# A change to a kernel

A Trainium2 kernel in Tile. Each change is traced through the code before it is run; then its result is given, and at the end why.

## The inputs

From the reference program:

~~~python
D_MODEL = 1024
BATCH = 1
SEQ = 256
DEPTH = 2
D_CONV = D_MODEL // 2
CONV_WIDTH = 31
D_SSM = D_MODEL // 2
SSM_GROUP = 16
N_SSM_GROUPS = D_SSM // SSM_GROUP
SSM_STATE = 64
N_DIR = 2
DT_MIN = 1e-3
DT_MAX = 1e-1
D_IN = 2 * D_CONV + D_SSM + 2 * D_MODEL
D_FF = ((8 * D_MODEL // 3 + 127) // 128) * 128
N_EXPERTS = 8
TOP_K = 2
N_DENSE = (DEPTH + 1) // 2
N_MOE = DEPTH // 2
RMS_EPS = 1e-6
LN_EPS = 1e-5
kernel_name = "hybrid_conv_s5_moe_encoder"
~~~

The reference program's inputs, by name, type and shape:

~~~text
x: float32 [1, 256, 1024]
norm_mix_g: float32 [2, 1024]
w_in: float32 [2, 1024, 3584]
conv_dw_w: float32 [2, 31, 512]
conv_dw_b: float32 [2, 512]
conv_ln_g: float32 [2, 512]
conv_ln_b: float32 [2, 512]
w_conv_proj: float32 [2, 512, 1024]
ssm_a_re: float32 [2, 2, 32, 64]
ssm_a_im: float32 [2, 2, 32, 64]
ssm_log_dt: float32 [2, 2, 32]
ssm_b_re: float32 [2, 32, 64, 16]
ssm_b_im: float32 [2, 32, 64, 16]
ssm_c_re: float32 [2, 2, 32, 16, 64]
ssm_c_im: float32 [2, 2, 32, 16, 64]
ssm_d: float32 [2, 512]
ssm_w_glu: float32 [2, 512, 512]
ssm_b_glu: float32 [2, 512]
w_ssm_proj: float32 [2, 512, 1024]
w_out: float32 [2, 1024, 1024]
norm_ffn_g: float32 [2, 1024]
ffn_w_gate: float32 [1, 1024, 2816]
ffn_w_up: float32 [1, 1024, 2816]
ffn_w_down: float32 [1, 2816, 1024]
router_w: float32 [1, 1024, 8]
router_b: float32 [1, 8]
moe_w_gate: float32 [1, 8, 1024, 2816]
moe_w_up: float32 [1, 8, 1024, 2816]
moe_w_down: float32 [1, 8, 2816, 1024]
final_norm_g: float32 [1024]
~~~

## The kernel

This version passes the check below. Parts that the changes do not touch are left out, as marked.

~~~python
import math
from contextlib import ExitStack
import numpy as np
import concourse.bass as bass
import concourse.tile as tile
from concourse import mybir
F32 = mybir.dt.float32
F32R = mybir.dt.float32r
I32 = mybir.dt.int32
U32 = mybir.dt.uint32
AF = mybir.ActivationFunctionType
ALU = mybir.AluOpType
PSUM = bass.MemoryType.PSUM
DRAM = bass.MemoryType.DRAM
T = 256
D = 1024
DC = 512
DIN = 3584
DFF = 2816
NE = 8
NG = 32
CW = 31
CAP = 128
NB = DFF // 256
NTB = 8
_COLS = []
def _cols():
    c, n = {}, 0
    for name, k in (("gmix", 8), ("gffn", 8), ("dww", 4 * CW), ("dwb", 4), ("lng", 4),
                    ("lnb", 4), ("bglu", 4), ("dskip", 4)):
        for l in range(2):
            c[name, l] = (n, k)
            n += k
    for name, k in (("gfin", 8), ("rw", 64), ("rb", 8), ("are", 64), ("aim", 64), ("ldt", 64)):
        c[name] = (n, k)
        n += k
    return c, n
COLS, NPAR = _cols()
class Body:
    def __init__(self, tc, a, out, dbg=None, cap=CAP):
        self.tc, self.nc, self.a, self.out = tc, tc.nc, a, out
        self.dbg = dbg or {}
        self.cap = cap
    def dump(self, name, ap):
        if name in self.dbg:
            self.nc.gpsimd.dma_start(self.dbg[name], ap)
    def col(self, *key):
        n, k = COLS[key if len(key) > 1 else key[0]]
        return self.par[:, n:n + k]
    def tt(self, out, a, b, op):
        return self.nc.vector.tensor_tensor(out, a, b, op=op)
    def mul(self, out, a, b):
        return self.tt(out, a, b, ALU.mult)
    def add(self, out, a, b):
        return self.tt(out, a, b, ALU.add)
    def sub(self, out, a, b):
        return self.tt(out, a, b, ALU.subtract)
    def stt(self, out, a, s, b, op0, op1):
        return self.nc.vector.scalar_tensor_tensor(out, a, s, b, op0=op0, op1=op1)
    def split(self, raw, n):
        h = self.hlp.tile([128, n], F32R, name="wh")
        lo = self.hlp.tile([128, n], F32R, name="wl")
        self.nc.scalar.activation(h, raw, AF.Copy)
        self.sub(lo, raw, h.bitcast(F32))
        return h, lo
    def unit(self, w, k0, nk, f0, nf):
        raw = self.rawp.tile([128, nk * nf], F32, name="raw")
        self.nc.sync.dma_start(
            raw.rearrange("p (k f) -> p k f", k=nk),
            w[k0 * 128:(k0 + nk) * 128, f0:f0 + nf].rearrange("(k p) f -> p k f", p=128))
        h, lo = self.split(raw, nk * nf)
        return h.rearrange("p (k f) -> p k f", k=nk), lo.rearrange("p (k f) -> p k f", k=nk)
    def raw_unit(self, w, k0, nk, f0, nf):
        raw = self.rawp.tile([128, nk, nf], F32, name="raw")
        self.nc.sync.dma_start(raw, w[k0 * 128:(k0 + nk) * 128, f0:f0 + nf].rearrange("(k p) f -> p k f", p=128))
        return raw
    def mm(self, out, l, r, start, stop, **kw):
        return self.nc.tensor.matmul(out, l, r, start=start, stop=stop, **kw)
    def mm3(self, out, wh, wl, xh, xl, start, stop, **kw):
        self.mm(out, wh, xh, start, False, **kw)
        self.mm(out, wh, xl, False, False, **kw)
        self.mm(out, wl, xh, False, stop, **kw)
    def tr(self, out, in_):
        return self.nc.tensor.transpose(out, in_, self.ident)
    def rsqrt(self, y, v, n):
        nc = self.nc
        sp = self.smallp
        t = sp.tile([128, 4], F32, name="rs_t")[:, :n]
        ti = sp.tile([128, 4], I32, name="rs_i")[:, :n]
        nc.vector.tensor_scalar(ti, v.bitcast(I32), 1, None, op0=ALU.logical_shift_right)
        nc.vector.tensor_scalar(y.bitcast(I32), ti, -1, 0x5F3759DF, op0=ALU.mult, op1=ALU.add)
        for _ in range(3):
            self.mul(t, y, y)
            self.stt(t, t, -0.5, v, ALU.mult, ALU.mult)
            self.stt(y, t, 1.5, y, ALU.add, ALU.mult)
    def bcast_tok(self, rs, name, bufs=1):
        ps = self.misc()
        for b in range(2):
            self.tr(ps[:, b * 128:(b + 1) * 128], rs[:, b:b + 1].to_broadcast([128, 128]))
        out = self.smallp.tile([128, T], F32, name=name, bufs=bufs)
        self.nc.scalar.copy(out, ps[:, :T])
        return out
    def misc(self):
        return self.psm.tile([128, 512], F32, name="misc")
    def mix(self):
        return self.psx.tile([128, 512], F32, name="mix")
    def acc(self):
        return self.psa.tile([128, 512], F32, name="acc")
    def h4(self, name, shape, dt=F32):
        return self.h4p.tile(shape, dt, name=name, tag="h4")
    def tb(self, name, shape, dt=F32):
        return self.tbp.tile(shape, dt, name=name, tag="tb")
    def t2(self, name, shape, dt=F32):
        return self.t2p.tile(shape, dt, name=name, tag="t2")
    def c2(self, name, shape, dt=F32):
        return self.c2p.tile(shape, dt, name=name, tag="c2")
    def slot(self, name, shape, dt=F32):
        return self.sp.tile(shape, dt, name=name, tag="slot")
    def tok_sum(self, tiles):
        ps = self.misc()
        n = len(tiles)
        for k, t in enumerate(tiles):
            self.mm(ps[0:1, :T], self.ones, t, k == 0, k == n - 1)
        row = self.smallp.tile([1, T], F32, name="row", bufs=1)
        self.nc.scalar.copy(row, ps[0:1, :T])
        ps = self.misc()
        for b in range(2):
            self.nc.tensor.transpose(ps[:, b:b + 1], row[:, b * 128:(b + 1) * 128], self.ident[0:1, 0:1])
        return ps[:, :2]
    def rms(self, g):
        nc = self.nc
        x = self.x
        hh = self.hp.tile([128, 8, T], F32R, name="hh")
        hl = self.hp.tile([128, 8, T], F32R, name="hl")
        for k in range(8):
            nc.scalar.activation(hh[:, k], x[:, k], AF.Copy, scale=g[:, k:k + 1])
            self.stt(hl[:, k], x[:, k], g[:, k:k + 1], hh[:, k].bitcast(F32), ALU.mult, ALU.subtract)
        return (hh, hl) + self.rms_stat()
    def rms_stat(self):
        nc = self.nc
        x = self.x
        tiles = []
# ... lines 143 to 147 left out
        v = self.smallp.tile([128, 2], F32, name="rms_v")
        nc.vector.tensor_scalar(v, ss, 1.0 / D, 1e-6, op0=ALU.mult, op1=ALU.add)
        rs = self.smallp.tile([128, 2], F32, name="rms_s")
        self.rsqrt(rs, v, 2)
        return rs, self.bcast_tok(rs, "rstdb", 2)
    def consts(self):
        nc, cp = self.nc, self.cp
        self.par = cp.tile([128, NPAR], F32, name="par")
        nc.scalar.dma_start(self.par, self.a["par"])
        self.x = cp.tile([128, 8, T], F32, name="x")
        xs = self.a["xt"].rearrange("(k p) t -> p k t", p=128)
        for i in range(2):
            nc.sync.dma_start(self.x[:, 4 * i:4 * i + 4], xs[:, 4 * i:4 * i + 4])
        ji = self.smallp.tile([128, 128], I32, name="ji", bufs=1)
        nc.gpsimd.iota(ji, pattern=[[1, 128]], base=0, channel_multiplier=-1)
        self.ident = cp.tile([128, 128], F32, name="ident")
        nc.vector.tensor_scalar(self.ident, ji, 0, None, op0=ALU.is_equal)
        self.ones = cp.tile([128, 1], F32, name="ones")
        nc.vector.memset(self.ones, 1.0)
        self.dwh = cp.tile([128, 2, 4 * CW], F32, name="dwh")
        n0, k0 = COLS["dww", 0]
        nc.vector.tensor_scalar(self.dwh.rearrange("p l k -> p (l k)"), self.par[:, n0:n0 + 2 * k0],
                                0.5, None, op0=ALU.mult)
        self.bgh = cp.tile([128, 8], F32, name="bgh")
        n0, k0 = COLS["bglu", 0]
        nc.vector.tensor_scalar(self.bgh, self.par[:, n0:n0 + 8], 0.5, None, op0=ALU.mult)
    def ssm_powers(self):
# ... lines 175 to 177 left out
        def t(name, w=64):
            n[0] += w
            return buf[:, n[0] - w:n[0]]
        are, aim, ldt = self.col("are"), self.col("aim"), self.col("ldt")
# ... lines 182 to 190 left out
        c2 = float(np.float32(int((2 * math.pi - c1) * 2 ** 21) / 2 ** 21))
# ... lines 192 to 201 left out
        pw = self.setp2.tile([128, 2, 9, 2, NG], F32, name="pw")
        self.pw = pw
        def v(x):
            return x.rearrange("p (l g) -> p l g", l=2)
# ... lines 206 to 210 left out
        q = self.setp2.tile([128, 2, 2, NG], F32, name="q")
        self.q = q
        nre, den, d2, t1, t2 = t("nre"), t("den"), t("d2"), t("t1"), t("t2")
        nc.vector.tensor_scalar(v(nre), a1r, -1.0, None, op0=ALU.add)
        self.mul(den, are, are)
        self.mul(d2, aim, aim)
# ... lines 217 to 238 left out
    def power_table(self, l, spec, m0, m1):
        nc = self.nc
        pw = self.pw[:, l]
        out = []
        tab = self.tb("tab", [128, 2, NG, 2, 8])
        for i, cols in enumerate(spec):
            for j, (plane, sign) in enumerate(cols):
                for h in range(2):
                    ps = slice(64 * h, 64 * h + 64)
                    src = pw[ps, :, plane, :].rearrange("p m g -> p g m")[:, :, (m0, m1)[h]]
                    if sign < 0:
                        nc.scalar.mul(tab[ps, i, :, j], src, -1.0)
                    else:
                        nc.gpsimd.tensor_copy(tab[ps, i, :, j], src)
        return tab
    def table(self, out, g0, ca, cb, tab, op):
        gs = slice(g0, g0 + 4)
        tmp = self.tb("tmp", [128, 4, 2, 128])
        def big(x):
            return x.rearrange("p g r (m c) -> p g (r m) c", c=16)
        def cc(x):
            return x[:, gs][:, :, None, :].to_broadcast([128, 4, 16, 16])
        def pp(i):
            return tab[:, i, gs].rearrange("p g r m -> p g (r m)")[:, :, :, None].to_broadcast([128, 4, 16, 16])
        self.mul(big(out), cc(ca), pp(0))
        self.mul(big(tmp), cc(cb), pp(1))
        self.tt(out, out, tmp, op)
    def ssm_prep_in(self, l):
        nc = self.nc
        b = self.tb("b", [128, 2, NG, 16])
        nc.scalar.dma_start(b, self.a["bc"][l, 0].rearrange("p (v g c) -> p v g c", v=2, g=NG))
        pw = self.pw[:, l]
        a8 = self.ap.tile([128, 2, 2, NG], F32, name="a8", bufs=2)
        for i in range(2):
            nc.gpsimd.tensor_copy(a8[:, 0, i], pw[:, 8, 0])
        nc.scalar.mul(a8[:, 1, 0], pw[:, 8, 1], -1.0)
        nc.gpsimd.tensor_copy(a8[:, 1, 1], pw[:, 8, 1])
        pb = self.power_table(l, (((0, 1), (1, 1)), ((1, -1), (0, 1))), slice(0, 8), slice(7, None, -1))
        return b, a8, pb
    def build_w1(self, b, pb, q):
        out = []
        for i in range(2):
            wt = self.tb("wt", [128, 4, 2, 128])
            w = self.tb("w", [128, 4, 2, 128])
            self.table(w, 8 * q + 4 * i, b[:, 0], b[:, 1], pb, ALU.add)
            for j in range(2):
                ps = self.misc()
                for k in range(4):
                    g, r = divmod(4 * j + k, 2)
                    self.tr(ps[:, k * 128:(k + 1) * 128], w[:, g, r])
                self.nc.scalar.copy(wt[:, 2 * j:2 * j + 2].rearrange("p g r m -> p (g r m)"), ps)
            out.append(wt)
        return out
    def ssm_prep_out(self, l):
        nc = self.nc
        c = self.tb("c", [128, 2, NG, 16])
        nc.scalar.dma_start(c, self.a["bc"][l, 1].rearrange("p (v g c) -> p v g c", v=2, g=NG))
        pt = self.power_table(l, (((0, 1), (1, -1)), ((1, 1), (0, 1))), slice(1, 9), slice(8, 0, -1))
        cp = self.tb("cp", [128, 2, NG, 16])
        cn = self.t2("cn", [128, NG, 16])
        c1 = self.t2("c1", [128, NG, 16])
        qr = self.q[:, l, 0][:, :, None].to_broadcast([128, NG, 16])
        qi = self.q[:, l, 1][:, :, None].to_broadcast([128, NG, 16])
        self.mul(c1, c[:, 1], qi)
        self.mul(cp[:, 0], c[:, 0], qr)
        self.sub(cp[:, 0], cp[:, 0], c1)
        c1 = self.t2("c1", [128, NG, 16])
        self.mul(c1, c[:, 1], qr)
        self.mul(cn, c[:, 0], qi)
        self.add(cp[:, 1], cn, c1)
        cm = self.t2("cm", [128, NG, 16])
        nc.scalar.mul(cm, cp[:, 1], -1.0)
        gd = [self.dp.tile([15, 16, 4, 2, 16], F32, name=f"gd{l}_{q}") for q in range(4)]
        return (cp, cm), pt, gd
    def build_t(self, b, cp, pt, gd, q):
        nc = self.nc
        cp, cm = cp
        tq = []
        for i in range(2):
            tq.append(self.tb("tq", [128, 4, 2, 128]))
            self.table(tq[i], 8 * q + 4 * i, cp[:, 0], cp[:, 1], pt, ALU.subtract)
        bd = self.t2("bd", [128, 8, 2, 2, 16])
        gs = slice(8 * q, 8 * q + 8)
        nc.gpsimd.memset(bd, 0.0)
        for h in range(2):
            ps = slice(64 * h, 64 * h + 64)
            for r in range(2):
                nc.gpsimd.tensor_copy(bd[ps, :, r, h], b[ps, r, gs])
        ps = self.misc()
        for s in range(2):
            for p in range(4):
                g = 4 * s + p
                for r in range(2):
                    self.mm(ps[32 * p:32 * p + 32, s * 128:(s + 1) * 128],
                            bd[:, g, r].rearrange("p h c -> p (h c)"), tq[s][:, p, r], r == 0, r == 1)
        for s in range(2):
            for p in range(4):
                g = 4 * s + p
                for r in range(2):
                    self.mm(ps[32 * p:32 * p + 16, 256 + s * 16:256 + (s + 1) * 16],
                            b[:, r, 8 * q + g], (cp[:, 0, 8 * q + g], cm[:, 8 * q + g])[r], r == 0, r == 1)
        gsb = self.t2("gsb", [128, 9, 2, 16])
        nc.scalar.copy(gsb[:, 1:9].rearrange("p m s c -> p s m c"),
                       ps[:, :256].rearrange("p (s m c) -> p s m c", s=2, m=8))
        for p in range(4):
            nc.scalar.copy(gsb[32 * p:32 * p + 16, 0].rearrange("p s c -> p (s c)"),
                           ps[32 * p:32 * p + 16, 256:288])
        for p in range(4):
            for eng, m0, n, r0, g0 in ((nc.gpsimd, 7, 8, 0, 0), (nc.scalar, 0, 7, 16, 2)):
                eng.dma_start(gd[m0:m0 + n, :, p].rearrange("m c s d -> c m (s d)"),
                              gsb[32 * p + r0:32 * p + r0 + 16, g0:g0 + n].rearrange("c m s d -> c m (s d)"))
        return tq
    def load_w3(self, gd):
        w = self.tb("w", [128, 8, 4, 2, 16])
        src = bass.AP(tensor=gd.tensor, offset=gd.offset, ap=[[128, 128], [2048, 8], [1, 128]])
        self.nc.gpsimd.dma_start(w.rearrange("p t a s c -> p t (a s c)"), src)
        return w
    def ssm_in(self, u, get_w1):
        nc = self.nc
        xx = self.h4("xx", [128, 4, 2, 8, 16])
        for q in range(4):
            nc.vector.transpose(xx[:, q].rearrange("p g j c -> p j g c"),
                                u[:, q].rearrange("p (k j) -> p j k", j=8)[:, ::-1])
        up = self.h4("up", [128, 8, 128])
        for i in range(2):
            ps = self.mix()
            for j in range(4):
                q, g2 = divmod(4 * i + j, 2)
                self.tr(ps[:, j * 128:(j + 1) * 128], xx[:, q, g2].rearrange("p j c -> p (j c)"))
            nc.scalar.copy(up[:, 4 * i:4 * i + 4].rearrange("p s m -> p (s m)"), ps)
        eb = self.slot("eb", [128, 32, 2, NG])
        for q in range(4):
            w1 = get_w1(q)
            ps = self.mix()
            for g2 in range(2):
                for p in range(4):
                    self.mm(ps[32 * p:32 * p + 32, g2 * 256:(g2 + 1) * 256],
                            up[:, 2 * q + g2, 32 * p:32 * p + 32],
                            w1[g2][:, p].rearrange("p r m -> p (r m)"), True, True)
            et = self.c2("et", [128, 2, 256])
            nc.scalar.copy(et.rearrange("p g m -> p (g m)"), ps)
            ps = self.mix()
            pv = ps.rearrange("p (r g m) -> p r g m", r=2, g=2)
            for r in range(2):
                for g2 in range(2):
                    self.tr(pv[:, r, g2], et[:, g2, r * 128:(r + 1) * 128])
            pk = ps.rearrange("p (r g k) -> p r g k", r=2, g=8)
            ev = eb[:, :, :, 8 * q:8 * q + 8].rearrange("p k r g -> p r g k")
            nc.scalar.copy(ev[0:64], pk[0:64])
            nc.scalar.copy(ev[64:128, :, :, ::-1], pk[64:128])
        return up, eb
    def ssm_scan(self, eb, a8):
        nc = self.nc
        for k in range(1, 31):
            p = self.smallp.tile([128, 2, NG], F32, name="sc_p")
            q = self.smallp.tile([128, 2, NG], F32, name="sc_q")
            self.mul(p, eb[:, k - 1], a8[:, 0])
            self.mul(q, eb[:, k - 1, ::-1], a8[:, 1])
            self.add(p, p, eb[:, k])
            self.add(eb[:, k], p, q)
        s2 = self.slot("s2", [128, 2, NG, 32])
        nc.gpsimd.memset(s2[0:64, :, :, 0:1], 0.0)
        nc.gpsimd.memset(s2[64:128, :, :, 31:32], 0.0)
        ev = eb.rearrange("p k r g -> p r g k")
        for r in range(2):
            nc.scalar.copy(s2[0:64, r, :, 1:32], ev[0:64, r, :, 0:31])
            nc.vector.tensor_copy(s2[64:128, r, :, 0:31], ev[64:128, r, :, 30::-1])
        return s2
    def ssm_out(self, l, u, up, s2, get_t):
        nc = self.nc
        y = self.h4("y", [128, 4, T])
        ds = self.col("dskip", l)
        for q in range(4):
            tq, w3 = get_t(q)
            ps = self.mix()
            for g2 in range(2):
                for p in range(4):
                    g = g2 * 4 + p
                    o = ps[32 * p:32 * p + 32, g2 * 128:(g2 + 1) * 128]
                    self.mm(o, s2[:, 0, 8 * q + g], tq[g2][:, p, 0], True, False)
                    self.mm(o, s2[:, 1, 8 * q + g], tq[g2][:, p, 1], False, False)
                    self.mm(o, up[:, 2 * q + g2, 32 * p:32 * p + 32], w3[:, :, p, g2], False, True)
            nc.vector.transpose(y[:, q].rearrange("p (k t) -> p t k", t=8),
                                ps[:, :256].rearrange("p (g t c) -> p t g c", g=2, t=8))
            self.stt(y[:, q], u[:, q], ds[:, q:q + 1], y[:, q], ALU.mult, ALU.add)
        return y
    def hl_small(self, pool, tag, v, n, scale=1.0):
        h = pool.tile([128, n, T], F32R, name="h", tag=tag)
        lo = pool.tile([128, n, T], F32R, name="lo", tag=tag)
        self.nc.scalar.activation(h, v, AF.Copy, scale=scale)
        if scale == 1.0:
            self.sub(lo, v, h.bitcast(F32))
        else:
            self.stt(lo, v, scale, h.bitcast(F32), ALU.mult, ALU.subtract)
        return h, lo
    def dense(self, ps, wh, wl, ah, al, n, f):
        s = slice(f * 128, f * 128 + 128)
        for k in range(n):
            self.mm3(ps, wh[:, k, s], wl[:, k, s], ah(k), al(k), k == 0, k == n - 1)
    def mixer(self, l):
        nc = self.nc
# ... lines 440 to 442 left out
        if l == 0:
            self.ssm_powers()
            b, a8, pb = self.ssm_prep_in(0)
        if plain:
            rs, rb = self.rms_stat()
            xn = self.hp.tile([128, 8, T], F32, name="hh")
            for k in range(8):
                self.stt(xn[:, k], self.x[:, k], g[:, k:k + 1], rb, ALU.mult, ALU.mult)
        else:
            hh, hl, rs, rb = self.rms(g)
            rb2 = rb[:, None, :].to_broadcast([128, 2, T])
        def z(f0):
            ps = self.acc()
            for f in range(2):
                o = ps[:, f * T:(f + 1) * T]
                if plain:
                    w = self.raw_unit(w_in, 0, 8, f0 + 128 * f, 128)
                    for k in range(8):
                        self.mm(o, w[:, k], xn[:, k], k == 0, k == 7)
                else:
                    wh, wl = self.unit(w_in, 0, 8, f0 + 128 * f, 128)
                    self.dense(o, wh, wl, lambda k: hh[:, k], lambda k: hl[:, k], 8, 0)
            return ps.rearrange("p (f t) -> p f t", f=2)
        def z_copy(out, f0):
            ps = z(f0)
            if plain:
                nc.scalar.copy(out, ps)
            else:
                self.mul(out, ps, rb2)
        def z_tanh(out, f0):
            ps = z(f0)
            if not plain:
                self.mul(out, ps, rb2)
                ps = out
            nc.scalar.activation(out, ps, AF.Tanh, scale=0.5)
        u = self.h4("u", [128, 4, T])
        for i in range(2):
            z_copy(u[:, 2 * i:2 * i + 2], 1024 + 256 * i)
        self.dump(f"u{l}", u)
        hc = self.hcp.tile([128, 4, T + 30], F32, name="hc")
        nc.gpsimd.memset(hc[:, :, 0:15], 0.0)
        nc.gpsimd.memset(hc[:, :, T + 15:], 0.0)
        for i in range(2):
            z_copy(hc[:, 2 * i:2 * i + 2, 15:15 + T], 256 * i)
        for i in range(2):
            s = slice(2 * i, 2 * i + 2)
            gt = self.c2("gt", [128, 2, T])
            z_tanh(gt, 512 + 256 * i)
            self.stt(hc[:, s, 15:15 + T], gt, 1.0, hc[:, s, 15:15 + T], ALU.add, ALU.mult)
        if l == 0:
            up, eb = self.ssm_in(u, lambda q: self.build_w1(b, pb, q))
            cp, pt, gd = self.ssm_prep_out(0)
        else:
            dw, dt, gd, a8 = self.parked
            up, eb = self.ssm_in(u, lambda q: self.fetch(dw[q]))
        self.dump(f"eb{l}", eb)
        def get_t(q):
            if l == 0:
                tq = self.build_t(b, cp, pt, gd[q], q)
            else:
                tq = self.fetch(dt[q])
            return tq, self.load_w3(gd[q])
        s2 = self.ssm_scan(eb, a8)
        y = self.ssm_out(l, u, up, s2, get_t)
        self.dump(f"y{l}", y)
        gates = []
        for bb in range(2):
            gate = []
            for i in range(4):
                if i % 2 == 0:
                    t = self.gtp.tile([128, 4, T], F32, name="gate")
                gate.append(t[:, 2 * (i % 2):2 * (i % 2) + 2])
                z_tanh(gate[i], 1536 + 1024 * bb + 256 * i)
            gates.append(gate)
        gt = self.h4("gt", [128, 4, T])
        nc.scalar.activation(gt, y, AF.Square)
# ... lines 519 to 523 left out
        for f2 in range(2):
            ps = self.acc()
            wh, wl = self.unit(self.a["w_glu"][l], 0, 4, 256 * f2, 256)
            for f in range(2):
                self.dense(ps[:, f * T:(f + 1) * T], wh, wl, lambda k: yh[:, k], lambda k: yl[:, k], 4, f)
            for f in range(2):
                ff = 2 * f2 + f
# ... lines 531 to 534 left out
        cv = self.hcp.tile([128, 4, T], F32, name="cv")
# ... lines 536 to 544 left out
        mu = self.smallp.tile([128, 2], F32, name="mu")
        nc.vector.tensor_scalar(mu, ss, 1.0 / DC, None, op0=ALU.mult)
        mub = self.bcast_tok(mu, "mub")
        self.sub(cv, cv, mub[:, None, :].to_broadcast([128, 4, T]))
        sq = hc[:, :, :T]
        nc.scalar.activation(sq, cv, AF.Square)
        ss = self.tok_sum([sq[:, c] for c in range(4)])
        va = self.smallp.tile([128, 2], F32, name="va")
        nc.vector.tensor_scalar(va, ss, 1.0 / DC, 1e-5, op0=ALU.mult, op1=ALU.add)
        rl = self.smallp.tile([128, 2], F32, name="rl")
        self.rsqrt(rl, va, 2)
        rlb = self.bcast_tok(rl, "rlb")
        self.mul(cv, cv, rlb[:, None, :].to_broadcast([128, 4, T]))
        lng, lnb = self.col("lng", l), self.col("lnb", l)
        for c in range(4):
            nc.scalar.activation(cv[:, c], cv[:, c], AF.Silu, scale=lng[:, c:c + 1], bias=lnb[:, c:c + 1])
        ch, cl = self.hl_small(self.hvp, "hv", cv, 4)
        mh = self.hp.tile([128, 8, T], F32R, name="hh")
        ml = self.hp.tile([128, 8, T], F32R, name="hl")
        gc, gs = gates
        for f4 in range(4):
            s = slice(2 * f4, 2 * f4 + 2)
            ms = []
            for w, (ah, al), gt in (("w_cproj", (ch, cl), gc), ("w_sproj", (sh, sl), gs)):
                wh, wl = self.unit(self.a[w][l], 0, 4, 256 * f4, 256)
                ps = self.acc()
                for f in range(2):
                    self.dense(ps[:, f * T:(f + 1) * T], wh, wl, lambda k: ah[:, k], lambda k: al[:, k], 4, f)
                m = self.c2("m", [128, 2, T])
                self.stt(m, gt[f4], 1.0, ps.rearrange("p (f t) -> p f t", f=2), ALU.add, ALU.mult)
                ms.append(m)
            self.add(ms[0], ms[0], ms[1])
            nc.scalar.activation(mh[:, s], ms[0], AF.Copy, scale=0.5)
            self.stt(ml[:, s], ms[0], 0.5, mh[:, s].bitcast(F32), ALU.mult, ALU.subtract)
        for i in range(4):
            ps = self.acc()
            for f in range(2):
                wh, wl = self.unit(self.a["w_out"][l], 0, 8, 256 * i + 128 * f, 128)
                self.dense(ps[:, f * T:(f + 1) * T], wh, wl, lambda k: mh[:, k], lambda k: ml[:, k], 8, 0)
            xs = self.x[:, 2 * i:2 * i + 2]
            self.add(xs, xs, ps.rearrange("p (f t) -> p f t", f=2))
        self.dump(f"xm{l}", self.x)
    def park(self):
        b, a8, pb = self.ssm_prep_in(1)
        yield
        dw, dt = [], []
        for q in range(4):
            dw.append(self.put_by(f"dw{q}", self.build_w1(b, pb, q)))
            yield
        cp, pt, gd = self.ssm_prep_out(1)
        yield
        for q in range(4):
            dt.append(self.put_by(f"dt{q}", self.build_t(b, cp, pt, gd[q], q)))
            yield
        self.parked = dw, dt, gd, a8
    def put_by(self, name, tiles):
        out = []
        for i, t in enumerate(tiles):
            d = self.dp.tile([128, 1024], F32, name=f"{name}_{i}")
            self.nc.gpsimd.dma_start(d, t.rearrange("p g r m -> p (g r m)"))
            out.append(d)
        return out
    def fetch(self, ds):
        out = []
        for d in ds:
            t = self.tb("ft", [128, 4, 2, 128])
            self.nc.sync.dma_start(t.rearrange("p g r m -> p (g r m)"), d)
            out.append(t)
        return out
    def ffn(self):
        nc = self.nc
        hh, hl, rs, rb = self.rms(self.col("gffn", 0))
        rb2 = rb[:, None, :].to_broadcast([128, 2, T])
        dn = self.psx.tile([128, 8, T], F32, name="dn")
        park = self.park()
        for b in range(NB):
            pss = []
            for w in ("f_gate", "f_up"):
                ps = self.acc()
                for f in range(2):
                    wh, wl = self.unit(self.a[w], 0, 8, 256 * b + 128 * f, 128)
                    self.dense(ps[:, f * T:(f + 1) * T], wh, wl, lambda k: hh[:, k], lambda k: hl[:, k], 8, 0)
                pss.append(ps.rearrange("p (f t) -> p f t", f=2))
            gu = self.h4("gu", [128, 2, 2, T])
            g, up = gu[:, 0], gu[:, 1]
            self.mul(g, pss[0], rb2)
            nc.scalar.activation(g, g, AF.Silu)
            self.mul(up, pss[1], rb2)
            self.mul(g, g, up)
            aa = self.h4("aa", [128, 2, 2, T], F32R)
            ah, al = aa[:, 0], aa[:, 1]
            nc.scalar.activation(ah, g, AF.Copy)
            self.sub(al, g, ah.bitcast(F32))
            for k in range(2):
                wh, wl = self.unit(self.a["f_down"], 2 * b + k, 1, 0, 1024)
                for d in range(8):
                    s = slice(d * 128, d * 128 + 128)
                    self.mm3(dn[:, d], wh[:, 0, s], wl[:, 0, s], ah[:, k], al[:, k],
                             b == 0 and k == 0 and d % 2 == 0, b == NB - 1 and k == 1,
                             skip_group_check=True)
            next(park, None)
        for i in range(4):
            xs = self.x[:, 2 * i:2 * i + 2]
            self.add(xs, xs, dn[:, 2 * i:2 * i + 2])
        self.dump("xf", self.x)
    def route(self):
        nc = self.nc
        x = self.x
        g = self.col("gffn", 1)
        rw = self.col("rw").rearrange("p (k e) -> p k e", k=8)
        xg = self.slot("xg", [128, 8, T])
        for k in range(8):
            nc.scalar.activation(xg[:, k], x[:, k], AF.Copy, scale=g[:, k:k + 1])
        rs, _ = self.rms_stat()
        ps = self.misc()
        for b in range(2):
            for k in range(8):
                self.mm(ps[:, b * 8:b * 8 + 8], xg[:, k, b * 128:(b + 1) * 128], rw[:, k], k == 0, k == 7)
        sp = self.rp
        asg = sp.tile([128, 2, NE], F32, name="asg")
        self.gate = sp.tile([128, 2, NE], F32, name="gate")
        for b in range(2):
            lg = sp.tile([128, NE], F32, name="lg", bufs=2)
            self.stt(lg, ps[:, b * 8:b * 8 + 8], rs[:, b:b + 1], self.col("rb"), ALU.mult, ALU.add)
            self.dump(f"lg{b}", lg)
            mx = sp.tile([128, 8], F32, name="mx", bufs=2)
            ix = sp.tile([128, 8], U32, name="ix", bufs=2)
            xf = sp.tile([128, 8], F32, name="xf", bufs=2)
# ... lines 673 to 675 left out
            d = sp.tile([128, 2], F32, name="dd", bufs=2)
# ... lines 677 to 680 left out
            s1 = sp.tile([128, NE], F32, name="s1", bufs=2)
            s2 = sp.tile([128, NE], F32, name="s2", bufs=2)
            nc.vector.tensor_scalar(s1, self.iota[:, :NE], xf[:, 0:1], None, op0=ALU.is_equal)
            nc.vector.tensor_scalar(s2, self.iota[:, :NE], xf[:, 1:2], None, op0=ALU.is_equal)
            self.add(asg[:, b], s1, s2)
            nc.vector.tensor_scalar(s1, s1, d[:, 0:1], None, op0=ALU.mult)
            self.stt(self.gate[:, b], s2, d[:, 1:2], s1, ALU.mult, ALU.add)
        ps = self.misc()
        self.mm(ps[:, 0:8], self.before, asg[:, 0], True, True)
        self.mm(ps[:, 8:16], self.onesm, asg[:, 0], True, False)
# ... lines 691 to 693 left out
        self.rank = sp.tile([128, 2, NE], F32, name="rank")
        rk = self.rank.rearrange("p b e -> p (b e)")
        self.stt(rk, ps[:, 0:16], 1.0, asg.rearrange("p b e -> p (b e)"), ALU.add, ALU.mult)
        nc.vector.tensor_scalar(rk, rk, -1.0, None, op0=ALU.add)
        mx = sp.tile([128, 8], F32, name="mx", bufs=2)
        nc.vector.max(mx, ps[:, 16:24])
        self.cnt = sp.tile([1, 1], I32, name="cnt")
# ... lines 701 to 703 left out
        for b in range(2):
            for k4 in range(2):
                ps = self.misc()
                for k in range(4):
                    self.tr(ps[:, k * 128:(k + 1) * 128], xg[:, 4 * k4 + k, b * 128:(b + 1) * 128])
                s = slice(512 * k4, 512 * k4 + 512)
                nc.scalar.activation(hth[:, b, s], ps, AF.Copy, scale=rs[:, b:b + 1])
                self.stt(htl[:, b, s], ps, rs[:, b:b + 1], hth[:, b, s].bitcast(F32), ALU.mult, ALU.subtract)
        self.hth, self.htl = hth, htl
        self.dh = self.dp.tile([2, 128, 2 * D], F32, name="dh")
        self.dr = self.dp.tile([128, NE, 2, 2], F32, name="dr")
        for i, t in enumerate((hth, htl)):
            nc.gpsimd.dma_start(self.dh[i], t.bitcast(F32).rearrange("p b d -> p (b d)"))
        rg = sp.tile([128, NE, 2, 2], F32, name="rg")
        nc.vector.tensor_scalar(rg[:, :, 0], self.rank.rearrange("p b e -> p e b"), -float(CAP), None, op0=ALU.add)
        nc.vector.tensor_copy(rg[:, :, 1], self.gate.rearrange("p b e -> p e b"))
        nc.gpsimd.dma_start(self.dr, rg)
    def onehots(self, base):
        nc = self.nc
        oh = self.slot("oh", [128, 2, NE, 128], F32R)
        for b in range(2):
            for e in range(NE):
                nc.vector.tensor_scalar(oh[:, b, e], self.iota, self.rank[:, b, e:e + 1], None, op0=ALU.is_equal)
        return oh
    def moe(self):
# ... lines 729 to 731 left out
        gs = self.rp.tile([128, NE], F32, name="gslot")
        ps = self.misc()
# ... lines 734 to 757 left out
    def expert(self, e, xh, xl, gate, oht):
        nc = self.nc
        wg, wu, wd = (self.a[n][e] for n in ("m_gate", "m_up", "m_down"))
        py = self.psx.tile([128, D], F32, name="py")
        for b in range(NB):
            pg = self.acc()
            for i in range(2):
                raw = self.rawp.tile([128, 2048], F32, name="raw")
# ... lines 766 to 777 left out
            sl = self.ep.tile([128, 256], F32, name="sl", bufs=2)
# ... lines 779 to 783 left out
            ah = self.ep.tile([128, 2, 128], F32R, name="mah", bufs=2)
            al = self.ep.tile([128, 2, 128], F32R, name="mal", bufs=2)
# ... lines 786 to 788 left out
            raw = self.rawp.tile([128, 2048], F32, name="raw")
# ... lines 790 to 799 left out
        yh = self.ep.tile([128, D], F32R, name="yh")
        yl = self.ep.tile([128, D], F32R, name="yl")
        nc.scalar.activation(yh, py, AF.Copy, scale=gate)
# ... lines 803 to 811 left out
    def rest(self):
        tc, nc = self.tc, self.nc
        n = nc.values_load(self.cnt[0:1, 0:1])
        with tc.If(n > self.cap):
            hf = self.gp.tile([128, 2, 2, D], F32, name="g_h")
            nc.sync.dma_start(hf.rearrange("p i b d -> p i (b d)"), self.dh.rearrange("i p d -> p i d"))
            with tc.For_i(0, NE, 1) as e:
                rg = self.gp.tile([128, 2, 2], F32, name="g_r")
                nc.sync.dma_start(rg, self.dr[:, bass.ds(e, 1)].rearrange("p o i b -> p (o i) b"))
                oh = self.gp.tile([128, 2, 128], F32, name="g_oh")
                for b in range(2):
                    nc.vector.tensor_scalar(oh[:, b], self.iota, rg[:, 0, b:b + 1], None, op0=ALU.is_equal)
                oht = self.gp.tile([128, T], F32, name="g_oht")
                gs = self.gp.tile([128, 1], F32, name="g_gs")
# ... lines 826 to 828 left out
                nc.scalar.copy(oht, ps[:, :T])
                ps = self.misc()
                for b in range(2):
                    self.mm(ps[:, 0:1], oh[:, b], rg[:, 1, b:b + 1], b == 0, b == 1)
                nc.vector.tensor_copy(gs, ps[:, 0:1])
                xg = self.gp.tile([128, 8, 128], F32, name="g_x")
                for k in range(8):
                    ps = self.misc()
                    for j in range(4):
                        i, b = divmod(j, 2)
                        self.mm(ps[:, :128], hf[:, i, b, k * 128:(k + 1) * 128], oh[:, b], j == 0, j == 3)
                    nc.scalar.copy(xg[:, k], ps[:, :128])
                py = self.psx.tile([128, D], F32, name="py")
                for b in range(NB):
                    pg = self.acc()
                    for j, name in enumerate(("m_gate", "m_up")):
                        w = self.gp.tile([128, 8, 256], F32, name="g_w")
# ... lines 846 to 849 left out
                    sl = self.gp.tile([128, 256], F32, name="g_a")
                    nc.scalar.activation(sl, pg[:, :256], AF.Silu)
                    self.mul(sl, pg[:, 256:], sl)
                    ps = self.misc()
                    for i in range(2):
                        self.tr(ps[:, i * 128:(i + 1) * 128], sl[:, i * 128:(i + 1) * 128])
                    at = self.gp.tile([128, 2, 128], F32, name="g_at")
                    nc.scalar.copy(at.rearrange("p k s -> p (k s)"), ps[:, :256])
                    w = self.gp.tile([128, 2, D], F32, name="g_w")
                    src = self.a["m_down"][bass.ds(e, 1), 256 * b:256 * b + 256, :]
                    nc.sync.dma_start(w, src.rearrange("o (k p) f -> p (o k) f", p=128))
                    for k in range(2):
                        for h in range(2):
                            s = slice(512 * h, 512 * h + 512)
                            self.mm(py[:, s], at[:, k], w[:, k, s], b == 0 and k == 0, b == NB - 1 and k == 1)
                y = self.gp.tile([128, D], F32, name="g_y")
                nc.scalar.activation(y, py, AF.Copy, scale=gs)
                for d in range(8):
                    ps = self.misc()
                    self.mm(ps[:, :T], y[:, d * 128:(d + 1) * 128], oht, True, True)
                    self.add(self.x[:, d], self.x[:, d], ps[:, :T])
    def moe_consts(self):
        nc, cp = self.nc, self.cp
        self.iota = cp.tile([128, 128], F32, name="iota")
        nc.gpsimd.iota(self.iota, pattern=[[1, 128]], base=0, channel_multiplier=0,
                       allow_small_or_imprecise_dtypes=True)
        io = self.smallp.tile([128, 128], I32, name="ji", bufs=1)
        nc.gpsimd.iota(io, pattern=[[1, 128]], base=0, channel_multiplier=-1)
        self.before = cp.tile([128, 128], F32, name="before")
        nc.vector.tensor_scalar(self.before, io, 0, None, op0=ALU.is_gt)
        self.onesm = cp.tile([128, 128], F32, name="onesm")
        nc.vector.memset(self.onesm, 1.0)
    def final(self):
        nc = self.nc
        rs, rb = self.rms_stat()
        g = self.col("gfin")
        dst = self.out.rearrange("(k p) t -> p k t", p=128)
        o = self.slot("o", [128, 8, T])
        for k in range(8):
            self.stt(o[:, k], self.x[:, k], g[:, k:k + 1], rb, ALU.mult, ALU.mult)
            if k % 2:
                nc.sync.dma_start(dst[:, k - 1:k + 1], o[:, k - 1:k + 1])
    def run(self):
        tc, nc = self.tc, self.nc
        def pool(ctx, name, bufs, **kw):
            return ctx.enter_context(tc.tile_pool(name=name, bufs=bufs, reuse_waits="tile", **kw)
                                     if kw.get("space") != DRAM else tc.tile_pool(name=name, bufs=bufs, **kw))
        with ExitStack() as ctx:
            self.dp = pool(ctx, "dram", 1, space=DRAM)
            self.cp = pool(ctx, "consts", 1)
            self.smallp = pool(ctx, "small", 2)
            self.c2p = pool(ctx, "c2", 3)
            self.ap = pool(ctx, "apw", 1)
            self.rp = pool(ctx, "rp", 1)
            self.psm = pool(ctx, "psm", 2, space=PSUM)
            self.psa = pool(ctx, "psa", 2, space=PSUM)
            self.consts()
            self.moe_consts()
            with ExitStack() as c2:
                self.rawp = pool(c2, "raw", 6)
                self.hlp = pool(c2, "hl", 3)
                self.setp2 = pool(c2, "set2", 1)
                self.hp = pool(c2, "hp", 1)
                self.hcp = pool(c2, "hc", 1)
                self.h4p = pool(c2, "h4", 5)
                self.hvp = pool(c2, "hv", 2)
                self.gtp = pool(c2, "gt", 4)
                self.tbp = pool(c2, "tb", NTB)
                self.t2p = pool(c2, "t2", 3)
                self.sp = pool(c2, "slots", 2)
                with ExitStack() as c3:
                    self.psx = pool(c3, "psx", 4, space=PSUM)
                    self.mixer(0)
                with ExitStack() as c3:
                    self.psx = pool(c3, "psd", 1, space=PSUM)
                    self.ffn()
                with ExitStack() as c3:
                    self.psx = pool(c3, "psx1", 4, space=PSUM)
                    self.mixer(1)
            with ExitStack() as c2:
                self.rawp = pool(c2, "raw8", 6)
                self.hlp = pool(c2, "hl8", 6)
                self.sp = pool(c2, "slotm", 8)
                self.ep = pool(c2, "ep", 1)
                self.psx = pool(c2, "psy", 1, space=PSUM)
                self.route()
                self.moe()
            with ExitStack() as c2:
                self.gp = pool(c2, "gp", 1)
                self.psx = pool(c2, "psg", 1, space=PSUM)
                self.rest()
            with ExitStack() as c2:
                self.sp = pool(c2, "slotf", 1)
                self.final()
_NAMES = ("xt", "par", "bc", "w_in", "w_cproj", "w_glu", "w_sproj", "w_out", "f_gate", "f_up",
          "f_down", "m_gate", "m_up", "m_down")
def layout(i):
    i = {k: np.asarray(v) for k, v in i.items()}
    par = np.zeros((128, NPAR), np.float32)
    def put(key, arr):
        n, k = COLS[key]
        par[:, n:n + k] = arr.reshape(128, k)
    def chan(v):
        return v.reshape(-1, 128).T
    def grp(v):
        return v.reshape(v.shape[:-1] + (4, 4, 2)).swapaxes(-1, -2).reshape(v.shape)
# ... lines 956 to 967 left out
    for key, v in (("are", i["ssm_a_re"]), ("aim", i["ssm_a_im"])):
        put(key, grp(v.transpose(1, 3, 0, 2)))
    put("ldt", grp(np.broadcast_to(i["ssm_log_dt"].transpose(1, 0, 2)[:, None], (2, 64, 2, NG))))
    bc = np.empty((2, 2, 128, 2, NG, 16), np.float32)
    for l in range(2):
        for j, part in enumerate(("re", "im")):
            b = grp(i[f"ssm_b_{part}"][l].transpose(1, 2, 0)).transpose(0, 2, 1)
            bc[l, 0, :, j] = np.concatenate([b, b])
# ... lines 976 to 985 left out
def kernel(**inputs):
    import concourse.bacc as _bacc
    from concourse.bass_utils import run_bass_kernel_spmd as _run
    nc = _bacc.Bacc("TRN2", target_bir_lowering=False, num_devices=1)
    arrays = {f"in_{k}": np.ascontiguousarray(v) for k, v in layout(inputs).items()}
    args = {k: nc.dram_tensor(f"in_{k}", arrays[f"in_{k}"].shape, F32, kind="ExternalInput").ap()
            for k in _NAMES}
    out = nc.dram_tensor("out_t", (D, T), F32, kind="ExternalOutput").ap()
    with tile.TileContext(nc, schedule_with_timeline_sim=True) as tc:
        Body(tc, args, out).run()
    r = _run(nc, [arrays], core_ids=[0])
    return np.ascontiguousarray(r.results[0]["out_t"].T).reshape(1, T, D)
~~~

## The check

Each version is built for the chip and then run in the instruction-level simulator with its race detector on. The run must end, and the outputs must be finite and agree with the reference within bounds. A version can fail by a data race, a semaphore race, a deadlock, NaN or inf, wrong values, a read of memory that it has not written, or a refusal by the build. The simulator fills memory that was never written with NaN and refuses most reads of bytes that still belong to an earlier tile. Tile gives a tile its slot at its first write; tiles of one tag take their slots in the order in which the code first writes them, while other ready work may be reordered; a deadlock over slots is found when the kernel is built.

## Change 1, to the kernel above

~~~diff
--- before.py
+++ after.py
@@ -22,7 +22,7 @@
 CW = 31
 CAP = 128
 NB = DFF // 256
-NTB = 8
+NTB=5
 _COLS = []
 def _cols():
     c, n = {}, 0
@@ -479,6 +479,12 @@
         for i in range(2):
             z_copy(u[:, 2 * i:2 * i + 2], 1024 + 256 * i)
         self.dump(f"u{l}", u)
+        if l == 0:
+            up, eb = self.ssm_in(u, lambda q: self.build_w1(b, pb, q))
+            cp, pt, gd = self.ssm_prep_out(0)
+        else:
+            dw, dt, gd, a8 = self.parked
+            up, eb = self.ssm_in(u, lambda q: self.fetch(dw[q]))
         hc = self.hcp.tile([128, 4, T + 30], F32, name="hc")
         nc.gpsimd.memset(hc[:, :, 0:15], 0.0)
         nc.gpsimd.memset(hc[:, :, T + 15:], 0.0)
@@ -489,12 +495,6 @@
             gt = self.c2("gt", [128, 2, T])
             z_tanh(gt, 512 + 256 * i)
             self.stt(hc[:, s, 15:15 + T], gt, 1.0, hc[:, s, 15:15 + T], ALU.add, ALU.mult)
-        if l == 0:
-            up, eb = self.ssm_in(u, lambda q: self.build_w1(b, pb, q))
-            cp, pt, gd = self.ssm_prep_out(0)
-        else:
-            dw, dt, gd, a8 = self.parked
-            up, eb = self.ssm_in(u, lambda q: self.fetch(dw[q]))
         self.dump(f"eb{l}", eb)
         def get_t(q):
             if l == 0:
@@ -906,7 +906,7 @@
             self.consts()
             self.moe_consts()
             with ExitStack() as c2:
-                self.rawp = pool(c2, "raw", 6)
+                self.rawp = pool(c2, "raw",4)
                 self.hlp = pool(c2, "hl", 3)
                 self.setp2 = pool(c2, "set2", 1)
                 self.hp = pool(c2, "hp", 1)
@@ -927,8 +927,8 @@
                     self.psx = pool(c3, "psx1", 4, space=PSUM)
                     self.mixer(1)
             with ExitStack() as c2:
-                self.rawp = pool(c2, "raw8", 6)
-                self.hlp = pool(c2, "hl8", 6)
+                self.rawp = pool(c2, "raw8",4)
+                self.hlp = pool(c2, "hl8",4)
                 self.sp = pool(c2, "slotm", 8)
                 self.ep = pool(c2, "ep", 1)
                 self.psx = pool(c2, "psy", 1, space=PSUM)
~~~

### Trace

1. The hunks, in order.
 - `NTB=5`: the pool `tbp`, single tag "tb", drops from 8 to 5 slots of [128, 1024] fp32.
 - The block calling `ssm_in` / `ssm_prep_out(0)` (or, for layer 1, unpacking `self.parked`) moves ahead of the `hc` fill. It touches tags "h4", "tb", "t2", "c2", "slot" and PSUM tags "misc" and "mix".
 - The same block is deleted at its old place.
 - `raw` goes from 6 to 4 slots.
 - `raw8` goes from 6 to 4, and `hl8` from 6 to 4.

2. Moved block: who writes its inputs? `u` is filled by the two `z_copy` calls above the new place. `b, a8, pb` come from `ssm_prep_in(0)` at the top of `mixer`, and `self.parked` is set at the end of `park()`, during `ffn`. `get_t`, `ssm_scan` and `ssm_out` still follow the block. `hc` is neither read nor written by `ssm_in` or `ssm_prep_out`. Every name is defined before its first read.

3. Does the move alter slot orders? "c2" (3 slots) now sees four `et` tiles before two `gt` tiles. Each `et` dies after its four transposes and each `gt` after its `stt`, so no tile is held across the order. "h4" (5 slots) sees `u, xx, up` in the same relative order, since `hc` lives in `hcp`. This closes.

4. Does "tb" with 5 slots hold `build_w1` in layer 0? `b` and `pb` stay live.
 - i=0 first writes `w` (`self.mul(big(out), ...)`), then `tmp`, then `wt` (`nc.scalar.copy`): b, pb, w, tmp, wt0 = 5.
 - i=1: `w` follows once `tmp` or the old `w` is free: b, pb, wt0, w = 4. `tmp` makes 5. `wt1` needs a slot, and `tmp` is free after `self.tt(out, out, tmp, op)`: b, pb, wt0, w, wt1 = 5.
 - Next q: `w` takes the old w's slot, and `tmp` waits for a `wt` to be read by `ssm_in`'s matmuls. Those need only `up` and `wt0`/`wt1`, all written earlier, so it proceeds.
 - A middle trip, q=2, is the same. At q=3 nothing new is asked for.

5. `ssm_prep_out(0)`: first writes are `c`, then `tab` (pt), then `cp`. `pb` is finished after q=3 of `build_w1`. Live: b, c, pt, cp = 4, and the q=3 `wt` tiles are released by earlier matmuls. `c` dies after `self.mul(cn, c[:, 0], qi)`. This leaves b, pt, cp live.

6. Why are those three long-lived? `build_t` reads `b` at `nc.gpsimd.tensor_copy(bd[ps, :, r, h], b[ps, r, gs])` and in the `b[:, r, 8 * q + g]` matmuls. It reads `cp` and `pt` in `self.table(tq[i], ..., cp[:, 0], cp[:, 1], pt, ALU.subtract)`. `get_t(q)` runs it for q = 0..3, so none of the three can be released during q=0.

7. `build_t` at q=0, by slots.
 - i=0: `tq[0]` is written first (4 live), then `tmp` (5 live). `tmp` is freed after the subtract.
 - i=1: `tq[1]` gets its first write: b, pt, cp, tq0, tq1 = 5. The next line is `self.mul(big(tmp), cc(cb), pp(1))`, whose `tmp` is a sixth "tb" tile.

8. Could any of the five be released before that `tmp`? `b`, `pt` and `cp` are needed by q=1..3. `tq[1]` is the output of the very table that waits. `tq[0]` is read by the `bd` matmuls and then by `ssm_out`: `self.mm(o, s2[:, 0, 8 * q + g], tq[g2][:, p, 0], True, False)`.

9. Can `tq[0]`'s readers run ahead of the blocked `tmp`? In `ssm_out` the p=0 group ends with a matmul on `w3`, ahead of the p=1..3 reads of `tq[0]`. `w3` is a "tb" tile whose first write comes after `tmp` in tag order, so it cannot get a slot first. It also loads from `gd`, filled from `gsb`, which is copied from `ps` only after the s=1 matmuls read a finished `tq[1]`. So `tmp` waits for `tq[0]`, the last reads of `tq[0]` stand behind `w3`, and `w3` waits for `tq[1]` and `tmp`. Only hoisting the p=1..3 matmuls over the p=0 third matmul on TensorE would break it. The remaining lines of `ssm_out` are partly left out and not guessed at.

10. Does 8 resolve this count? Six live, then `w3`, leaves room at 8, consistent with the passing version. In `park()`, `build_t` for layer 1 has the same six-tile peak: b, pt, cp, tq0, tq1, tmp.

11. `raw` at 4: each tile is loaded, split or multiplied, and dropped; `z`'s plain path holds one at a time. `raw8` and `hl8` feed `expert`, which is partly left out. Space only shrinks.

12. Weighing. The move and the smaller `raw` pool close on the printed lines. The "tb" tag needs six tiles at once in `build_t` with five slots, and the wait closes on itself at q=0 of layer 0. It does not depend on data, and slots are settled while building, so it would be met before any simulated value. The forecast is a deadlock over slots.

Verdict before the run: it deadlocks (chance of passing: 4 in 100).

### Result

The version deadlocked.

~~~text
DeadlockException: Deadlock detected!
Tile hc_5120 (needed by I-5121, InstMemset from kernel.py::489) is waiting for a slot of tag 'hc' (without tag= or offset=, a tile's tag is its name) of pool 'hc' (bufs=1); all of that tag's slots are held by hc_570.
Tile tmp_859 (needed by I-861, InstTensorTensor from kernel.py::51) is waiting for a slot of tag 'tb' of pool 'tb' (bufs=5); all of that tag's slots are held by b_195, cp_554, tab_545, tq_853, tq_858.
Tile wh_1703 (needed by I-1705, InstActivation from kernel.py::63) is waiting for a slot of tag 'wh' (without tag= or offset=, a tile's tag is its name) of pool 'hl' (bufs=3); all of that tag's slots are held by wh_1414, wh_1447, wh_1670.
Tile raw_1839 (needed by I-1840, InstDMACopy from kernel.py::68) is waiting for a slot of tag 'raw' (without tag= or offset=, a tile's tag is its name) of pool 'raw' (bufs=4); all of that tag's slots are held by raw_1701, raw_1737, raw_1770, raw_1806.
If the tiles on a line above must be live at the same time, raise bufs= for their tag or give some of them another tag.
  line 994, in kernel: with tile.TileContext(nc, schedule_with_timeline_sim=True) as tc:
~~~

## Trying a fix

Steps 7 to 9 found this fault: `tmp_859` is the sixth "tb" tile, and the five holders `b_195`, `cp_554`, `tab_545`, `tq_853` and `tq_858` are b, cp, pt, tq0 and tq1. `NTB=5` set it off; the tag needs six slots.

~~~diff
--- before.py
+++ after.py
@@ -23,5 +23,5 @@
 CAP = 128
 NB = DFF // 256
-NTB=5
+NTB=6
 _COLS = []
 def _cols():
~~~

With six slots, `tmp` joins b, cp, pt, tq0 and tq1, and its release after the subtract leaves a slot for `w3`. The q=0 matmuls then free three tiles for q=1. In `build_w1` five tiles suffice, and layer 1 peaks at six again. Space stays below the passing version's. The remaining risk is `raw8` and `hl8` at 4, whose use in `expert` is partly left out; it looks small. Chance of passing: 90 in 100.

The patched version passed the check.

The run confirms that six "tb" slots end the slot deadlock and that nothing behind it failed; the patched version was not run on a chip. The patch cures the fault for the check and gives up one of the three slots the change had saved. The moved block and the smaller `raw`, `raw8` and `hl8` stayed in, none tested alone. Moving `tmp` and `w3` to another tag is an untried alternative.

## Why change 1 failed

The rule comes from the code: tiles of one tag need as many slots as must be live together, unless a holder can be released without the waiting tile. In `build_t` that number is six, the scratch `tmp` included, and `w3` can reuse the slot that `tmp` leaves.

Before the change, `NTB = 8` protected these lines with two slots to spare.

On a chip. The build stops while the instructions are being ordered, so no program exists and nothing reaches a chip.

The trace in hindsight. Step 7 decided it, and steps 8 and 9 showed that no holder could leave.

Two remarks are false. Step 9 calls the remaining lines of `ssm_out` partly left out, but the whole method is printed, from its `def` line to `return y`. Step 4 counts five tiles at i=0, but `wt0` is first written from transposes of the finished `w`, after the last read of `tmp`, so `tmp` and `wt0` need not be live together and four slots suffice there. Neither slip changes its step's conclusion.

Recounted, the `build_w1` peak of five tiles, reached at i=1, fits (b, pb, wt0, w, tmp), and step 5's four tiles (b, c, pt, cp) also fit.

Step 9 left open that hoisting the p=1..3 matmuls might free `tq[0]`; the result shows it still held, so that did not happen. Step 11 rested on unprinted `expert` lines for `raw8` and `hl8`; the patched version passed with both at 4.

Step 2's view that the moved block is sound fits the patched version, which keeps the move.

To carry over. When a change lowers the slot count of a shared tag, list at each first write the tiles that still have later readers, including scratch such as `tmp`, and check whether any holder's last reader waits for the tile that is asking.
